# A change to a kernel

A Trainium2 kernel in Tile. Each change is traced through the code before it is run; then its result is given, and at the end why.

## The inputs

From the reference program:

~~~python
D_MODEL = 2048
BATCH = 1
SEQ = 256
DEPTH = 2
HEAD_DIM = 128
ROT_DIM = HEAD_DIM // 4
ROPE_THETA = 500000.0
NORM_EPS = 1e-6
D_FF = 4 * D_MODEL
D_PLE = 256
N_A_LAYERS = DEPTH // 2
N_B_LAYERS = DEPTH - N_A_LAYERS
QBLOCK = 128
NEG_INF = -1e30
FORCE_SCORE = 1e9
TINY = 1e-20
DILATED_GROUPS = ((128, 1), (512, 4), (2048, 16))
HEADS_PER_GROUP_A = D_MODEL // (2 * HEAD_DIM)
NSA_HEADS = D_MODEL // HEAD_DIM
NSA_KV_GROUPS = 4
CMP_LEN = 32
CMP_STRIDE = 16
CMP_HIDDEN = 2 * HEAD_DIM
SLC_LEN = 64
SLC_TOP_N = 16
WIN_LEN = 512
N_NSA_BRANCH = 3
kernel_name = "yoco_dilated_nsa_hybrid"
_drawn_inputs = setup_inputs
def setup_inputs(seed: int = 0) -> dict:
    key = jax.random.key(seed)
    ks = jax.random.split(key, 24)
    f32 = jnp.float32
    def nrm(k, shape, fan_in, scale=1.0):
        return jax.random.normal(k, shape, f32) * (scale * fan_in ** -0.5)
    def gain(k, shape):
        return 1.0 + 0.02 * jax.random.normal(k, shape, f32)
    GA = len(DILATED_GROUPS)
    a_in_cols = 3 * GA * HEADS_PER_GROUP_A * HEAD_DIM
    a_out_rows = HEADS_PER_GROUP_A * HEAD_DIM
    b_q_cols = NSA_HEADS * HEAD_DIM + N_NSA_BRANCH * NSA_HEADS
    kv_cols = 6 * NSA_KV_GROUPS * HEAD_DIM
    return {
        "x": jax.random.normal(ks[0], (BATCH, SEQ, D_MODEL), f32),
        "p": jax.random.normal(ks[1], (DEPTH, BATCH, SEQ, D_PLE), f32),
        "a_w_in": nrm(ks[2], (N_A_LAYERS, D_MODEL, a_in_cols), D_MODEL),
        "a_w_out": nrm(ks[3], (N_A_LAYERS, a_out_rows, D_MODEL), a_out_rows),
        "b_w_qg": nrm(ks[4], (N_B_LAYERS, D_MODEL, b_q_cols), D_MODEL),
        "b_w_out": nrm(ks[5], (N_B_LAYERS, NSA_HEADS * HEAD_DIM, D_MODEL), NSA_HEADS * HEAD_DIM),
        "kv_norm_g": gain(ks[6], (D_MODEL,)),
        "w_kv_shared": nrm(ks[7], (D_MODEL, kv_cols), D_MODEL),
        "cmp_pe_k": 0.1 * jax.random.normal(ks[8], (CMP_LEN, HEAD_DIM), f32),
        "cmp_w1_k": nrm(ks[9], (CMP_LEN * HEAD_DIM, CMP_HIDDEN), CMP_LEN * HEAD_DIM),
        "cmp_w2_k": nrm(ks[10], (CMP_HIDDEN, HEAD_DIM), CMP_HIDDEN, 2.0),
        "cmp_pe_v": 0.1 * jax.random.normal(ks[11], (CMP_LEN, HEAD_DIM), f32),
        "cmp_w1_v": nrm(ks[12], (CMP_LEN * HEAD_DIM, CMP_HIDDEN), CMP_LEN * HEAD_DIM),
        "cmp_w2_v": nrm(ks[13], (CMP_HIDDEN, HEAD_DIM), CMP_HIDDEN, 2.0),
        "attn_norm_g": gain(ks[14], (DEPTH, D_MODEL)),
        "mlp_norm_g": gain(ks[15], (DEPTH, D_MODEL)),
        "mlp_w1": nrm(ks[16], (DEPTH, D_MODEL, D_FF), D_MODEL),
        "mlp_w2": nrm(ks[17], (DEPTH, D_FF, D_MODEL), D_FF, 0.5),
        "ple_norm_g": gain(ks[18], (DEPTH, D_MODEL)),
        "ple_w_gate": nrm(ks[19], (DEPTH, D_MODEL, D_MODEL), D_MODEL),
        "ple_w_proj": nrm(ks[20], (DEPTH, D_PLE, D_MODEL), D_PLE, 0.5),
        "final_norm_g": gain(ks[21], (D_MODEL,)),
    }
def setup_inputs(seed=0):
    import zlib
    import numpy as np
    out = dict(_drawn_inputs(seed))
    spreads = {}
    factors = {'kv_norm_g': 6.148,
     'cmp_pe_k': 4.098,
     'attn_norm_g': 6.448,
     'mlp_norm_g': 3.634,
     'ple_norm_g': 64.0,
     'final_norm_g': 7.596,
     'cmp_pe_v': 8.0}
    for name, (base, spread) in spreads.items():
        noise = np.random.default_rng([zlib.crc32(name.encode()), seed]).standard_normal(out[name].shape)
        drawn = base * np.exp(spread * noise) if base else spread * noise
        out[name] = __import__('jax').numpy.asarray(drawn.astype(out[name].dtype))
    for name, factor in factors.items():
        out[name] = (out[name] * factor).astype(out[name].dtype)
    return out
~~~

## The kernel

This version passes the check below. Parts that the changes do not touch are left out, as marked.

~~~python
import math
from contextlib import ExitStack
import numpy as np
import concourse.bass as bass
import concourse.tile as tile
from concourse import mybir
from concourse._compat import with_exitstack
F32 = mybir.dt.float32
F32R = mybir.dt.float32r
AF = mybir.ActivationFunctionType
ALU = mybir.AluOpType
P = 128
D = 2048
T = 256
KT = D // P
DH = 128
EPS = 1e-6
SCALE = DH ** -0.5
NEG = -1e30
TINY = 1e-20
HA = 8
NGA = 3
HB = 16
GB = 4
NFB = 4
CH = 1024
ROPE_SWAP = [(j + 16) % 32 for j in range(32)]
DMA_AHEAD = 7
SPLIT_AHEAD = 3
RAW_BUFS, HI_BUFS, LO_BUFS = 4, 6, 5
G_ATTN, G_MLP, G_PLE, G_KV, G_FIN = 0, 2, 4, 6, 7
def f32(ap):
    return ap.bitcast(F32)
class Program:
    def __init__(self):
        self.steps, self.active, self.waiting, self.after = [], [], [], []
    def op(self, fn):
        self.steps.append((None, fn))
    def chunk(self, src, fn):
        self.steps.append((src, fn))
    def collect(self, fn):
        kept, self.steps = self.steps, []
        fn()
        got, self.steps = self.steps, kept
        return got
    def advance(self):
        started, self.waiting = self.waiting, []
        going = []
        for g in self.active + started:
            try:
                (self.after if next(g) == "tensor" else going).append(g)
            except StopIteration:
                pass
        self.active = going
    def finish_tensor(self):
        after, self.after = self.after, []
        for g in after:
            self.begin(g)
    def until(self, cond):
        for _ in range(100):
            if cond():
                return
            self.advance()
            self.finish_tensor()
        raise RuntimeError("a step waits for what no earlier step makes")
    def begin(self, g):
        try:
            next(g)
            self.active.append(g)
        except StopIteration:
            pass
    def run(self, load, copy, sub):
        srcs = [s for s, _ in self.steps if s is not None]
        raw, hi, lo = {}, {}, {}
        loaded = at = copied = subbed = 0
        for src, fn in self.steps:
            if src is None:
                g = fn()
                if g is not None:
                    self.begin(g)
                continue
# ... lines 82 to 90 left out
            while copied < loaded and copied <= at + ahead + (ahead > 0):
                hi[copied] = copy(copied, raw[copied])
                copied += 1
            while subbed < copied and subbed <= at + ahead:
                lo[subbed] = sub(subbed, raw.pop(subbed), hi[subbed])
                subbed += 1
            if not starting:
                self.advance()
            self.waiting += fn(hi.pop(at), lo.pop(at)) or []
            self.finish_tensor()
            at += 1
        self.until(lambda: not self.active and not self.waiting)
@with_exitstack
def kernel_body(ctx: ExitStack, tc: tile.TileContext, a: dict, out: bass.AP):
# ... lines 105 to 107 left out
    const = ctx.enter_context(tc.tile_pool(name="const", bufs=1))
    xpool = ctx.enter_context(tc.tile_pool(name="x", bufs=1))
    stat = ctx.enter_context(tc.tile_pool(name="stat", bufs=2))
    tmp = ctx.enter_context(tc.tile_pool(name="tmp", bufs=2))
    xap = ctx.enter_context(tc.tile_pool(name="xa", bufs=KT))
    wpool = ctx.enter_context(tc.tile_pool(name="w", bufs=4))
    pspool = ctx.enter_context(tc.tile_pool(name="ps", bufs=1, space=bass.MemoryType.PSUM))
    cur = {}
    def open_pool(key):
        es = ExitStack()
        cur[key] = es.enter_context(tc.tile_pool(name=key, reuse_waits="tile", bufs=1))
        cur[key + "/es"] = es
    def close_pool(key):
        cur.pop(key)
        cur.pop(key + "/es").close()
    def bank():
        return pspool.tile([P, 512], F32, tag="mm", name="mm", bufs=4)
    def banks2():
        return pspool.tile([P, 2, 512], F32, tag="at", name="at", bufs=2)
    gains = const.tile([P, 8, KT], F32, name="gains")
    nc.scalar.dma_start(gains, a["gains"])
    xp = [xpool.tile([P, 2 * T], F32, name=f"x{j}") for j in range(KT // 2)]
    x = [xp[k // 2][:, k % 2 * T:(k % 2 + 1) * T] for k in range(KT)]
    ones = const.tile([P, P], F32, name="ones")
    nc.vector.memset(ones, 1.0)
    ident = const.tile([P, P], F32, name="ident")
    ropeC = const.tile([32, T], F32, name="ropeC")
    ropeS = const.tile([32, T], F32, name="ropeS")
    pair = const.tile([P, 64], F32, name="pair")
    warm = const.tile([P, 1], F32, name="warm")
    nc.scalar.copy(warm, ones[:, :1])
    def load_x(j, half=None):
        c = slice(0, 2 * T) if half is None else slice(half * T, (half + 1) * T)
        nc.sync.dma_start(xp[j][:, c], a["xT"][:, j * 2 * T:(j + 1) * 2 * T][:, c])
    def load(n, src):
        t = wpool.tile([P, CH], F32, tag="raw", name="raw", bufs=RAW_BUFS)
        for c in pieces(n):
            nc.sync.dma_start(t[:, c], src[:, c])
        if n < KT // 2 - 1:
            load_x(n + 1)
        return t
    def pieces(n):
        return [slice(0, CH // 2), slice(CH // 2, CH)] if n == 0 else [slice(0, CH)]
    def copy(n, t):
        hi = wpool.tile([P, CH], F32R, tag="hi", name="whi", bufs=HI_BUFS)
        for c in pieces(n):
            nc.scalar.copy(hi[:, c], t[:, c])
        return hi
    def sub(n, t, hi):
        lo = wpool.tile([P, CH], F32R, tag="lo", name="wlo", bufs=LO_BUFS)
        for c in pieces(n):
            nc.vector.tensor_sub(lo[:, c], t[:, c], f32(hi)[:, c])
        return lo
    class Norm:
        def __init__(self):
            self.acc, self.n, self.done, self.r = None, 0, 0, None
        def square(self, k, eng=None):
            s = stat.tile([P, T], F32, tag="acc", name="acc") if self.n == 0 else \
                tmp.tile([P, T], F32, tag="sq", name="sq", bufs=3)
            if self.n == 0:
                self.acc = s
            if eng is None:
                nc.scalar.activation(s, x[k], AF.Square)
            else:
                eng.tensor_mul(s, x[k], x[k])
            self.n += 1
            return s
        def add(self, s, eng=None):
            if s is not self.acc:
                (eng or nc.vector).tensor_add(self.acc, self.acc, s)
            self.done += 1
        def column(self, parts):
            ps = banks2()[:, 0, :] if parity[0] else bank()
            for j in range(2):
                for i, p in enumerate(parts):
                    nc.tensor.matmul(ps[:, j:j + 1], p[:, j * P:(j + 1) * P], ones[:, :1],
                                     start=i == 0, stop=i == len(parts) - 1)
            return ps
        def root(self, ps):
            self.v, self.z = (stat.tile([P, 2], F32, tag=n, name=n) for n in ("sv", "sz"))
            nc.vector.tensor_scalar(self.v, ps[:, :2], 1.0 / D, EPS, op0=ALU.mult, op1=ALU.add)
            nc.scalar.activation(self.z, self.v, AF.Sqrt)
        def invert(self):
            v, z = self.v, self.z
            y, r = (stat.tile([P, 2], F32, tag=n, name=n) for n in ("sy", "col"))
            nc.vector.reciprocal(y, z)
            nc.vector.tensor_mul(z, y, y)
            nc.vector.scalar_tensor_tensor(z, z, -0.5, v, op0=ALU.mult, op1=ALU.mult)
            nc.vector.scalar_tensor_tensor(r, z, 1.5, y, op0=ALU.add, op1=ALU.mult)
            self.diag = stat.tile([P, T], F32, tag="diag", name="diag", bufs=1)
            for j in range(2):
                nc.vector.tensor_scalar_mul(self.diag[:, j * P:(j + 1) * P], ident, r[:, j:j + 1])
            self.col = r
        def spread(self, ps):
            nc.tensor.matmul(ps[:, 128:128 + T], ones, self.diag, start=True, stop=True)
            return ps[:, 128:128 + T]
        def factor(self, roped=False):
            while self.done < KT:
                yield
            yield "tensor"
# ... lines 208 to 215 left out
            r = stat.tile([P, T], F32, tag="sr", name="sr", bufs=1)
            nc.scalar.copy(r, rp)
            if roped:
                yield
                self.rc = stat.tile([P, T], F32, tag="rc", name="rc", bufs=1)
                self.rs = stat.tile([32, T], F32, tag="rs", name="rs", bufs=1)
# ... lines 222 to 226 left out
        def rb(self):
            return self.r
    def split_hi(k, gi):
        t = xap.tile([P, 2 * T], F32R, tag="xa", name="xa")
        nc.scalar.activation(t[:, :T], x[k], AF.Identity, scale=gains[:, gi, k:k + 1])
        return t
    def split_lo(t, k, gi):
        nc.vector.scalar_tensor_tensor(t[:, T:], x[k], gains[:, gi, k:k + 1], f32(t[:, :T]),
                                       op0=ALU.mult, op1=ALU.subtract)
    def split_x(k, gi, to):
        t = split_hi(k, gi)
        yield
        split_lo(t, k, gi)
        to[k] = t
    def renorm(k, gi, to, norm):
        t = split_hi(k, gi)
        s = norm.square(k)
        yield
        split_lo(t, k, gi)
        to[k] = t
        norm.add(s)
    def have(acts, k):
        prog.until(lambda: acts[k] is not None)
        return acts[k]
    def mm_tile(ps, hi, lo, col, rhs, first, last):
        nc.tensor.matmul(ps, hi[:, col:col + P], rhs, start=first, stop=False)
        nc.tensor.matmul(ps[:, :T], lo[:, col:col + P], rhs[:, :T], start=False, stop=last)
    def sum_halves(ps):
        s = tmp.tile([P, T], F32, tag="es", name="es", bufs=4)
        nc.scalar.copy(s, ps[:, :T])
        t = tmp.tile([P, T], F32, tag="et", name="et", bufs=7)
        nc.vector.tensor_add(t, ps[:, T:], s)
        return t
    parity = [0]
    def four_banks():
        parity[0] ^= 1
        if parity[0]:
            return [bank() for _ in range(4)]
        return [p[:, i, :] for p in (banks2(), banks2()) for i in range(2)]
    def delayed(g, n):
        for _ in range(n):
            yield
        yield from g
    def quad(src, nk, acts, done, hooks=None, single_ring=False, late=False):
        st = []
        for c in range(nk // 2):
            def step(hi, lo, c=c):
                if c == 0:
                    st.extend([bank() for _ in range(4)] if single_ring else four_banks())
                for i in range(2):
                    have(acts, 2 * c + i)
                for f in range(4):
                    for i in range(2):
                        k = 2 * c + i
                        mm_tile(st[f], hi, lo, i * 512 + f * P, acts[k], k == 0, k == nk - 1)
                if c < nk // 2 - 1:
                    return []
                return [delayed(done(f, st[f]), f // 2 if late else 0) for f in range(4)]
            prog.chunk(src(c), step)
            for fn in (hooks or {}).get(c, ()):
                prog.op(fn)
    def single(src, acts, done, mid=(), ring=bank, one_half=False):
        st = []
        for c in range(2):
            def step(hi, lo, c=c):
                if c == 0:
                    st.append(ring())
                for i in range(8):
                    k = 8 * c + i
                    if one_half:
                        xg, ps = have(acts, k), st[0][:, :T]
                        wh, wl = hi[:, i * P:(i + 1) * P], lo[:, i * P:(i + 1) * P]
                        nc.tensor.matmul(ps, wh, xg[:, :T], start=k == 0, stop=False)
                        nc.tensor.matmul(ps, wh, xg[:, T:], start=False, stop=False)
                        nc.tensor.matmul(ps, wl, xg[:, :T], start=False, stop=k == KT - 1)
                        continue
                    mm_tile(st[0], hi, lo, i * P, have(acts, k), k == 0, k == KT - 1)
                return [done(st[0])] if c else []
            prog.chunk(src(c), step)
            if c == 0:
                for fn in mid:
                    prog.op(fn)
    def token_major(src, acts, done, hooks=None, ring=bank):
        st = []
        for c in range(KT // 2):
            def step(hi, lo, c=c):
                if c == 0:
                    if ring is bank:
                        st.extend([bank(), bank()])
                    else:
                        b = banks2()
                        st.extend([b[:, 0, :], b[:, 1, :]])
                for i in range(2):
                    k = 2 * c + i
                    xg = have(acts, k)
                    wh, wl = hi[:, i * 512:(i + 1) * 512], lo[:, i * 512:(i + 1) * 512]
                    for j in range(2):
                        xh, xl = xg[:, j * P:(j + 1) * P], xg[:, T + j * P:T + (j + 1) * P]
                        nc.tensor.matmul(st[j], xh, wh, start=k == 0, stop=False)
                        nc.tensor.matmul(st[j], xl, wh, start=False, stop=False)
                        nc.tensor.matmul(st[j], xh, wl, start=False, stop=k == KT - 1)
                return [done(j, st[j]) for j in range(2)] if c == KT // 2 - 1 else []
            prog.chunk(src(c), step)
            for fn in (hooks or {}).get(c, ()):
                prog.op(fn)
    def to_head(ps, norm, dst, roped, mark, late=0):
        t = sum_halves(ps)
        for _ in range(1 + late):
            yield
        while norm.r is None:
            yield
        if callable(dst):
            dst = dst()
        if not roped:
            nc.vector.tensor_mul(dst, t, norm.rb)
        else:
            sh = tmp.tile([32, T], F32, tag="rsh", name="rsh", bufs=2)
            nc.vector.stream_shuffle(sh, t[:32, :], ROPE_SWAP)
            nc.vector.tensor_mul(dst, t, norm.rc)
            nc.vector.tensor_mul(sh, sh, norm.rs)
            nc.vector.tensor_add(dst[:32, :], dst[:32, :], sh)
        mark()
    def split_to(dst, src):
        nc.scalar.copy(dst[:, :T], src)
        yield
        nc.vector.tensor_sub(dst[:, T:], src, f32(dst[:, :T]))
    def add_to_x(k, ps):
        nc.vector.tensor_add(x[k], ps[:, :T], x[k])
        nc.vector.tensor_add(x[k], ps[:, T:], x[k])
    def new_x():
        return [None] * KT
    def out_proj(src, nk, oT, gi, to, norm, hooks, single_ring):
        for q in range(4):
            def done(f, ps, q=q):
                add_to_x(4 * q + f, ps)
                yield
                yield from renorm(4 * q + f, gi, to, norm)
            quad(lambda c, q=q: src[q * (nk // 2) + c], nk, oT, done, hooks if q == 0 else None,
                 single_ring and q == 0, True)
            if q == 0 and single_ring:
                prog.op(lambda: parity.__setitem__(0, 1))
    def mlp(layer, xg, norm, to, norm2):
        for b in range(NFB):
            h = [None] * 16
            for q in range(4):
                def done(f, ps, q=q, h=h):
                    t = sum_halves(ps)
                    yield
                    while norm.r is None:
                        yield
                    nc.vector.scalar_tensor_tensor(t, t, 0.0, norm.rb, op0=ALU.max, op1=ALU.mult)
                    yield
                    nc.scalar.activation(t, t, AF.Square)
                    ht = cur["h"].tile([P, 2 * T], F32R, tag="h", name="h", bufs=20)
                    yield from split_to(ht, t)
                    h[4 * q + f] = ht
                base = layer * 128 + (b * 4 + q) * 8
                quad(lambda c, base=base: a["w1"][base + c], KT, xg, done,
                     {4: [norm.factor]} if b == 0 and q == 0 else None, late=True)
            for q in range(4):
                def done(f, ps, q=q, b=b):
                    k = 4 * q + f
                    add_to_x(k, ps)
                    if b == NFB - 1:
                        yield
                        yield from renorm(k, G_PLE + layer, to, norm2)
                base = layer * 128 + (b * 4 + q) * 8
                quad(lambda c, base=base: a["w2"][base + c], 16, h, done, late=True)
    def load_p(layer, to):
        for k in range(2):
            s = cur["h"].tile([P, T], F32, tag="ps", name="ps", bufs=2)
            nc.gpsimd.dma_start(s, a["pT"][layer][:, k * T:(k + 1) * T])
            t = cur["h"].tile([P, 2 * T], F32R, tag="pg", name="pg", bufs=2)
            yield
            yield from split_to(t, s)
            to[k] = t
    def ple(layer, pg, xg, norm, nxt, norm2, last):
        pj = [None] * KT
        def last_gate(ps):
            k = KT - 1
            prog.until(lambda: norm2.done == k)
            t = tmp.tile([P, T], F32, tag="et", name="et", bufs=7)
            nc.vector.tensor_mul(t, ps[:, :T], norm.rb)
            nc.scalar.activation(t, t, AF.Sigmoid)
            nc.scalar.activation(warm, ones[:, :1], AF.Sqrt)
            nc.vector.tensor_mul(t, t, pj[k])
            nc.vector.tensor_add(x[k], x[k], t)
            s = norm2.square(k, nc.vector)
            col = norm2.column([norm2.acc, s])
            norm2.root(col)
            nc.scalar.activation(x[k], x[k], AF.Identity, scale=gains[:, G_FIN, k:k + 1])
            norm2.invert()
            r = norm2.spread(col)
            for i, (k0, n) in enumerate([(0, 1), (1, 1)] + [(2 * j, 2) for j in range(1, KT // 2)]):
                y = xp[k0 // 2][:, k0 % 2 * T:(k0 % 2 + n) * T]
                y3 = y.rearrange("p (n t) -> p n t", t=T)
                nc.vector.tensor_mul(y3, y3, r[:, None, :].to_broadcast([P, n, T]))
                (nc.sync, nc.scalar)[i % 2].dma_start(out[:, k0 * T:(k0 + n) * T], y)
            return
            yield
        def gate_done(k, ps):
            t = sum_halves(ps)
            for _ in range(k % 4 // 2):
                yield
            while norm.r is None:
                yield
            nc.vector.tensor_mul(t, t, norm.rb)
            yield
            nc.scalar.activation(t, t, AF.Sigmoid)
            yield
            nc.vector.tensor_mul(t, t, pj[k])
            nc.vector.tensor_add(x[k], x[k], t)
            yield
            if last or k < 12:
                s = norm2.square(k)
                if last:
                    nc.scalar.activation(x[k], x[k], AF.Identity, scale=gains[:, G_FIN, k:k + 1])
                yield
                norm2.add(s)
            else:
                yield from renorm(k, G_KV, nxt, norm2)
        for q in range(4):
            def proj_done(f, ps, q=q):
                s = tmp.tile([P, T], F32, tag="es", name="es", bufs=4)
                nc.scalar.copy(s, ps[:, :T])
                t = cur["h"].tile([P, T], F32, tag="pj", name="pj", bufs=8)
                nc.vector.tensor_add(t, ps[:, T:], s)
                pj[4 * q + f] = t
                return
                yield
            quad(lambda c, q=q: a["w_proj"][layer * 4 + q], 2, pg, proj_done)
            hooks = {4: [norm.factor]} if q == 0 else {}
            if q == 3 and not last:
                for c in range(6):
                    hooks[c] = [lambda k=k: split_x(k, G_KV, nxt) for k in (2 * c, 2 * c + 1)]
            if q == 3 and last:
                for f in range(4):
                    single(lambda c, f=f: a["w_gl"][2 * f + c], xg,
                           (lambda ps, k=12 + f: gate_done(k, ps)) if f < 3 else last_gate,
                           ring=lambda: banks2()[:, 0, :], one_half=f == 3)
            else:
                quad(lambda c, q=q: a["w_gate"][layer * 32 + q * 8 + c], KT, xg,
                     lambda f, ps, q=q: gate_done(4 * q + f, ps), hooks)
    n_a0, n_m0, n_p0, n_b1, n_m1, n_p1, n_fin = (Norm() for _ in range(7))
    x_a0, x_m0, x_p0, x_kv, x_a1, x_m1, x_p1 = (new_x() for _ in range(7))
    def start0():
        load_x(0, 0)
        load_x(0, 1)
        open_pool("A")
        pa = cur["A"]
        cur["mA0"] = pa.tile([P, NGA * P], F32, name="mA0")
        cur["mA1"] = pa.tile([P, NGA * T], F32, name="mA1")
    def tables():
        nc.sync.dma_start(ident, a["ident"])
        nc.sync.dma_start(ropeC, a["ropeC"])
        nc.sync.dma_start(ropeS, a["ropeS"])
        nc.sync.dma_start(cur["mA0"], a["mA0"])
        nc.sync.dma_start(cur["mA1"], a["mA1"])
    prog.op(start0)
    def start_x(k):
        return split_x(k, G_ATTN, x_a0)
    prog.op(lambda: start_x(0))
    prog.op(lambda: start_x(1))
    def square_pair(j):
        pa = cur["A"]
        if j == 0:
            cur["sum2"] = pa.tile([P, NGA * (P + T)], F32, name="p", tag="p")[:, :2 * T]
        total = cur["sum2"]
        s = pa.tile([P, 2 * T], F32, tag="v1", name="v1", bufs=3) if j else total
        nc.scalar.activation(s, xp[j], AF.Square)
        yield
        if j:
            nc.vector.tensor_add(total, total, s)
        if j == KT // 2 - 1:
            n_a0.acc = stat.tile([P, T], F32, tag="acc", name="acc")
            nc.vector.tensor_add(n_a0.acc, total[:, :T], total[:, T:])
            n_a0.done = KT
    qk, va, ready = {}, {}, {}
    oT = [None] * HA
    def qk_done(h, i, ps):
        if i == 0:
            qk[h] = cur["A"].tile([P, 6 * T], F32, tag="qk", name="qk", bufs=2)
            ready[h] = 0
        def mark():
            ready[h] += 1
        yield from to_head(ps, n_a0, qk[h][:, i * T:(i + 1) * T], True, mark)
    def v_done(u, j, ps):
        while n_a0.r is None:
            yield
        v = cur["A"].tile([P, 512], F32, tag="v1", name="v1", bufs=3) if j else \
            cur["A"].tile([P, 2, 512], F32R, tag="v0", name="v0", bufs=3)
        col = n_a0.col[:, j:j + 1]
        nc.scalar.activation(v if j else v[:, 0], ps, AF.Identity, scale=col)
        if not j:
            yield
            nc.vector.scalar_tensor_tensor(v[:, 1], ps, col, f32(v[:, 0]), op0=ALU.mult, op1=ALU.subtract)
        va[u, j] = v
    sm = {}
    def a_scores(h):
        prog.until(lambda: ready.get(h) == 6)
        sb = banks2()
        flat, s0 = sb.rearrange("p a b -> p (a b)"), bank()
        for g in range(NGA):
            q, k = qk[h][:, g * T:(g + 1) * T], qk[h][:, (3 + g) * T:(4 + g) * T]
            nc.tensor.matmul(s0[:, g * P:(g + 1) * P], q[:, :P], k[:, :P], start=True, stop=True)
            nc.tensor.matmul(flat[:, g * T:(g + 1) * T], q[:, P:], k, start=True, stop=True)
        yield
        pa = cur["A"]
        p = pa.tile([P, NGA * (P + T)], F32, tag="p", name="p")
        s4 = pa.tile([P, 4], F32, tag="s4", name="s4", bufs=2)
        lo, parts = 0, []
        for j, (src, mask) in enumerate(((s0, cur["mA0"]), (flat, cur["mA1"]))):
            w = mask.shape[1]
            parts.append(p[:, lo:lo + w])
            nc.vector.tensor_tensor_reduce(out=parts[j], in0=src[:, :w], in1=mask, scale=-SCALE, scalar=3e38,
                                           op0=ALU.add, op1=ALU.min, accum_out=s4[:, j:j + 1])
            lo += w
        yield
        for j, d in enumerate(parts):
            nc.scalar.activation(d, d, AF.Exp, bias=s4[:, j:j + 1], scale=-1.0, accum_out=s4[:, 2 + j:3 + j])
        yield
        nc.vector.reciprocal(s4[:, 2:4], s4[:, 2:4])
        for j, d in enumerate(parts):
            nc.vector.tensor_scalar_mul(d, d, s4[:, 2 + j:3 + j])
        sm[h] = p
    def a_transpose(h):
        prog.until(lambda: h in sm)
        p = sm.pop(h)
        sb = banks2()
        flat, t0 = sb.rearrange("p a b -> p (a b)"), bank()
        w = NGA * P
        for g in range(NGA):
            nc.tensor.transpose(flat[:, g * T:g * T + P], p[:, g * P:(g + 1) * P], ident)
            nc.tensor.transpose(flat[:, g * T + P:(g + 1) * T], p[:, w + g * T:w + g * T + P], ident)
        for g in range(NGA):
            nc.tensor.transpose(t0[:, g * P:(g + 1) * P], p[:, w + g * T + P:w + (g + 1) * T], ident)
        yield
        pt = cur["A"].tile([P, NGA, 2, T], F32R, tag="pt", name="pt", bufs=2)
        pl = cur["A"].tile([P, w], F32, tag="pl", name="pl", bufs=2)
        early = flat[:, :NGA * T].rearrange("p (g t) -> p g t", g=NGA)
        nc.scalar.copy(pt[:, :, 0, :], early)
        nc.scalar.copy(pl, t0[:, :w])
        yield
        nc.vector.tensor_sub(pt[:, :, 1, :], early, f32(pt[:, :, 0, :]))
        sm[h, "T"] = pt, pl
    def a_pv(h, wide=False):
        units = {divmod(3 * h + g, 4)[0] for g in range(NGA)}
        prog.until(lambda: (h, "T") in sm and all((u, j) in va for u in units for j in range(2)))
        pt, pl = sm.pop((h, "T"))
        pv = (banks2()[:, 0, :] if wide else bank())[:, :T]
        for g in range(NGA):
            u, c = divmod(3 * h + g, 4)
            c = slice(c * P, (c + 1) * P)
            if g:
                nc.tensor.matmul(pv[:, P:], va[u, 1][:, c], pl[:, g * P:(g + 1) * P], start=False, stop=False)
            for vp, pp in ((0, 0), (0, 1), (1, 0)):
                nc.tensor.matmul(pv, va[u, 0][:, vp, c], pt[:, g, pp, :], start=g == vp == pp == 0,
                                 stop=g == NGA - 1 and vp == 1)
            if g == 0:
                nc.tensor.matmul(pv[:, P:], va[u, 1][:, c], pl[:, :P], start=False, stop=False)
        yield
        o = cur["A"].tile([P, 2 * T], F32R, tag="oT", name="oT", bufs=HA)
        yield from split_to(o, pv)
        oT[h] = o
    def v_unit(u, hooks=None, ring=bank):
        token_major(lambda c: a["w_v"][u * 8 + c], x_a0, lambda j, ps: v_done(u, j, ps), hooks, ring)
    hooks = {c: [lambda k=k: start_x(k) for k in (2 * c + 2, 2 * c + 3)] for c in range(7)}
    hooks[4].append(tables)
    v_unit(0, hooks, banks2)
    prog.op(lambda: nc.vector.tensor_add(pair, ident[:, :64], ident[:, 64:]) and None)
    for h in range(HA):
        for i in range(6):
            single(lambda c, h=h, i=i: a["w_qk"][(h * 6 + i) * 2 + c], x_a0,
                   lambda ps, h=h, i=i: qk_done(h, i, ps),
                   [lambda h=h: a_scores(h - 1)] if h and i == 1 else
                   [lambda h=h: a_transpose(h - 1)] if h and i == 3 else
                   [lambda i=i: square_pair(2 * i)] if not h and i < 4 else ())
            if not h and i < 4:
                prog.op(lambda i=i: square_pair(2 * i + 1))
            if not h and i == 3:
                prog.op(lambda: n_a0.factor(True))
            if 0 < h < HA - 1 and i == 4:
                prog.op(lambda h=h: a_pv(h - 1))
# ... lines 610 to 615 left out
    out_proj(a["w_oA"], HA, oT, G_MLP, x_m0, n_m0,
             {0: [lambda: a_pv(HA - 2, True)], 1: [lambda: a_pv(HA - 1, True)]}, True)
    prog.op(lambda: close_pool("A"))
    prog.op(lambda: open_pool("h"))
    p0, p1 = [None] * 2, [None] * 2
    prog.op(lambda: load_p(0, p0))
    mlp(0, x_m0, n_m0, x_p0, n_p0)
    ple(0, p0, x_p0, n_p0, x_kv, n_b1, False)
    kvt, zt = {}, {}
    def start1():
        while x_kv[KT - 1] is None or n_b1.r is None:
            yield
        close_pool("h")
# ... lines 629 to 634 left out
        kvt["vc"] = pb.tile([P, GB * DH], F32R, name="vc")
        nc.gpsimd.memset(f32(kvt["vc"]), 0.0)
        kvt["m0"] = pb.tile([P, P], F32, name="m0")
        kvt["m1"] = pb.tile([P, T], F32, name="m1")
        kvt["mc"] = pb.tile([P, 2, 2, 16], F32, name="mc")
# ... lines 640 to 642 left out
        kvt["gs"] = pb.tile([P, 2, 64], F32, name="gs")
        for j in range(2):
            kvt["pc", j] = pb.tile([P, P], F32R, name=f"pc{j}")
            kvt["pcT", j] = pb.tile([P, T], F32R, name=f"pcT{j}")
            for n in ("pc", "pcT"):
                nc.gpsimd.memset(f32(kvt[n, j]), 0.0)
        for n in ("w2_k", "w2_v"):
            zt[n] = pb.tile([P, 2, DH], F32, name=n)
            nc.gpsimd.dma_start(zt[n], a[n])
        for n in ("rcC", "rcS"):
            zt[n] = pb.tile([64, 32], F32, name=n)
# ... lines 654 to 656 left out
        for n in ("rk", "rv"):
            zt[n] = pc.tile([P, GB * T], F32, name=n)
        for j in range(2):
            zt["z", j] = pc.tile([P, 8, 2, GB, 16], F32R, name=f"z{j}")
            nc.gpsimd.memset(f32(zt["z", j]), 0.0)
        for n in ("pe_k", "pe_v"):
            zt[n] = pc.tile([P, 32], F32, name=n)
            nc.gpsimd.dma_start(zt[n], a[n])
    KW = 16 + 2 * T
    def k_or_o():
        return cur["O"].tile([P, 2 * KW], F32R, tag="ko", name="ko", bufs=HB // 2)
    def kt(g, part):
        return kvt["k", g][:, part * KW:(part + 1) * KW]
    def kt_blocks(g, part, i):
        return kt(g, part)[:, 16:].rearrange("p (j n t) -> p j n t", j=2, n=2)[:, :, i, :]
    def raw_quad(n, i, hooks=None):
        def done(f, ps):
            def mark():
                ready[n] = ready.get(n, 0) + 1
            yield from to_head(ps, n_b1, lambda: zt[n][:, f * T:(f + 1) * T], False, mark, f)
        quad(lambda c: a["w_kv"][i * 8 + c], KT, x_kv, done, hooks)
    def key_quad(n, i, which, hooks=None):
        def done(f, ps):
            t = tmp.tile([P, T], F32, tag="et", name="et", bufs=7)
            yield from to_head(ps, n_b1, t, True, lambda: None, 2 * f)
            t2 = t.rearrange("p (j t) -> p j t", j=2)
            yield
            nc.scalar.copy(kt_blocks(f, 0, which), t2)
            yield
            nc.vector.tensor_sub(kt_blocks(f, 1, which), t2, f32(kt_blocks(f, 0, which)))
            ready[n] = ready.get(n, 0) + 1
        quad(lambda c: a["w_kv"][i * 8 + c], KT, x_kv, done, hooks)
    def value_unit(n, i, hooks=None):
        def done(j, ps):
            col = n_b1.col[:, j:j + 1]
            if (n, 0) not in kvt:
                value_tiles(n, cur["S"])
            if j:
                nc.scalar.activation(kvt[n, 1], ps, AF.Identity, scale=col)
            else:
                v = kvt[n, 0]
                nc.scalar.activation(v[:, 0], ps, AF.Identity, scale=col)
                yield
                nc.vector.scalar_tensor_tensor(v[:, 1], ps, col, f32(v[:, 0]), op0=ALU.mult, op1=ALU.subtract)
            ready[n, j] = True
        token_major(lambda c: a["w_kv"][i * 8 + c], x_kv, done, hooks, banks2)
    def z_group(n, b):
        prog.until(lambda: ready.get("r" + n) == GB)
        raw, pe, z = zt["r" + n], zt["pe_" + n], zt["z", b % 2]
        zf = cur["C"].tile([P, GB, 15, 8], F32, tag="zf", name="zf", bufs=2)
# ... lines 707 to 713 left out
        for g in range(GB):
            nc.scalar.copy(h4[:, g], zf[:, g])
        yield
        for g in range(GB):
            nc.vector.tensor_sub(l4[:, g], zf[:, g], f32(h4[:, g]))
        ready["z", n, b] = True
    def compress(n, ring, then):
        st = []
        for c in range(8):
            def step(hi, lo, c=c):
                b = c // 2
                prog.until(lambda: ("z", n, b) in ready)
                z = zt["z", b % 2]
                if c == 0:
                    st.append(ring()[:, :256])
                for i in range(4):
                    zl = z[:, 4 * (c % 2) + i].rearrange("p a g n -> p (a g n)")
                    cols = slice(i * 256, (i + 1) * 256)
                    nc.tensor.matmul(st[0], zl, hi[:, cols], start=c == 0 and i == 0, stop=False)
                    nc.tensor.matmul(st[0], zl, lo[:, cols], start=False, stop=c == 7 and i == 3)
                return [gelu(n, st[0])] if c == 7 else []
            prog.chunk(a["w_c1"][(0 if n == "k" else 8) + c], step)
            if c % 2 == 1:
# ... lines 737 to 739 left out
    def gelu(n, ps):
        s = tmp.tile([P, T], F32, tag="et", name="et", bufs=7)
        nc.scalar.copy(s, ps)
        yield
        yield "tensor"
        y = bank()[:64, :256]
        nc.tensor.matmul(y, pair, s, start=True, stop=True)
        yield
        t = tmp.tile([64, T], F32, tag="et", name="et", bufs=7)
        u = tmp.tile([64, T], F32, tag="et", name="et", bufs=7)
# ... lines 750 to 758 left out
        yield "tensor"
        ps = bank()
        for k in range(2):
            nc.tensor.transpose(ps[:, k * 64:(k + 1) * 64], u[:, k * P:(k + 1) * P], ident[:64, :64])
        yield
        if n == "k":
            uT = cur["B"].tile([P, P], F32, name="uT", tag="uT", bufs=1)
            nc.scalar.copy(uT, ps[:, :P])
        else:
            uT = cur["B"].tile([P, 8, 3, 16], F32, name="uT3")
            nc.scalar.copy(uT, ps[:, :P].rearrange("p (b n) -> p b n", n=16)[:, :, None, :]
                           .to_broadcast([P, 8, 3, 16]))
        yield
        yield "tensor"
        yield from (comp_k(uT) if n == "k" else comp_v(uT))
    def comp_k(uT):
        ps = bank()
        for k in range(2):
            nc.tensor.matmul(ps[:64, :DH], uT[:, k * 64:(k + 1) * 64], zt["w2_k"][:, k, :],
                             start=k == 0, stop=k == 1)
        yield
        kc = cur["B"].tile([64, DH], F32, name="kc")
        nc.scalar.mul(kc, ps[:64, :DH], 0.5)
        yield
        w = cur["B"].tile([64, 32], F32, name="kcr")
# ... lines 784 to 788 left out
        yield "tensor"
        ps = bank()
        nc.tensor.transpose(ps[:, :64], kc, ident[:64, :64])
        yield
        for g in range(GB):
            nc.scalar.copy(kt(g, 0)[:, :16], ps[:, 16 * g:16 * g + 16])
        yield
        for g in range(GB):
            nc.vector.tensor_sub(kt(g, 1)[:, :16], ps[:, 16 * g:16 * g + 16], f32(kt(g, 0)[:, :16]))
        ready["kc"] = True
    def comp_v(uT):
        ps = bank()
        for g in range(GB):
            for k in range(2):
                nc.tensor.matmul(ps[:48, g * DH:(g + 1) * DH], uT[:, 4 * k + g].rearrange("p a n -> p (a n)"),
                                 zt["w2_v"][:, k, :], start=k == 0, stop=k == 1)
        yield
        v = kvt["vc"]
        nc.scalar.mul(v[:48], ps[:48, :], 0.5)
        yield
        nc.vector.scalar_tensor_tensor(v[32:48], ps[32:48, :], 0.5, f32(v[32:48]), op0=ALU.mult, op1=ALU.subtract)
        ready["vc"] = True
    def zipped(one, two):
        for i in range(max(len(one), len(two))):
            prog.steps += one[i] if i < len(one) else []
            prog.steps += two[i] if i < len(two) else []
    def by_chunk(steps):
        out = []
        for s in steps:
            if s[0] is not None:
                out.append([])
            out[-1].append(s)
        return out
    def both(f, g):
        zipped(by_chunk(prog.collect(f)), by_chunk(prog.collect(g)))
    key_quad("ks", 2, 0, {4: [lambda: n_b1.factor(True)], 7: [start1]})
    key_quad("kw", 4, 1)
    raw_quad("rk", 0)
    raw_quad("rv", 1, {5: [lambda: z_group("k", 0)], 6: [lambda: z_group("k", 1)]})
    both(lambda: compress("k", bank, "v"), lambda: value_unit("vs", 3))
    both(lambda: compress("v", bank, None),
         lambda: value_unit("vw", 5, {c: [lambda k=k: split_x(k, G_ATTN + 1, x_a1) for k in (2 * c, 2 * c + 1)]
                                      for c in range(8)}))
    def value_tiles(n, pool):
        kvt[n, 0] = pool.tile([P, 2, GB * DH], F32R, name=n + "0")
        kvt[n, 1] = pool.tile([P, GB * DH], F32, name=n + "1")
    def start_heads():
        close_pool("C")
        open_pool("S")
    prog.op(start_heads)
    def pt_tile():
        return cur["S"].tile([P, 6 * T], F32R, tag="pt", name="pt", bufs=1)
    def q_tile():
        return cur["S"].tile([P, 2 * T], F32R, tag="qT", name="qT", bufs=1)
    def gates(hi, lo):
        def go():
            hi3, lo3 = (f32(t).rearrange("p (k c) -> p k c", c=64) for t in (hi, lo))
            w = []
            for t in (pt_tile(), q_tile()):
                t4 = t.rearrange("p (k a c) -> p k a c", a=2, c=64)
                k0 = len(w)
                w += [t[:, k * P:(k + 1) * P] for k in range(t4.shape[1])]
                nc.scalar.copy(t4[:, :, 0, :], hi3[:, k0:len(w)])
                nc.vector.tensor_copy(t4[:, :, 1, :], lo3[:, k0:len(w)])
            yield
            yield "tensor"
            ps = bank()
            for k in range(KT):
                nc.tensor.matmul(ps, w[k], have(x_a1, k),
# ... lines 858 to 861 left out
            yield "tensor"
            ps = bank()
            for j in range(2):
                nc.tensor.matmul(ps[:, j * 64:(j + 1) * 64], t[:, j * P:(j + 1) * P], pair, start=True, stop=True)
            yield
            for j in range(2):
# ... lines 868 to 870 left out
            for j in range(2):
                g = kvt["gs"][:, j, :HB]
                nc.vector.tensor_scalar_mul(g, g, kvt["mc"][:, 1, j, 0:1])
            ready["gs"] = True
        return [go()]
    prog.chunk(a["w_g"], gates)
    qT = {}
    def q_done(h, ps):
        t = sum_halves(ps)
        sh = tmp.tile([32, T], F32, tag="rsh", name="rsh", bufs=2)
        nc.vector.stream_shuffle(sh, t[:32, :], ROPE_SWAP)
        nc.vector.tensor_mul(t, t, n_b1.rc)
        nc.vector.tensor_mul(sh, sh, n_b1.rs)
        nc.vector.tensor_add(t[:32, :], t[:32, :], sh)
        yield
        d = q_tile()
        nc.scalar.copy(d[:, :T], t)
        nc.vector.tensor_sub(d[:, T:], t, f32(d[:, :T]))
        qT[h] = d
    def b_scores(h, ring=bank):
        prog.until(lambda: h in qT and "kc" in ready)
        g = h // 4
        q = qT.pop(h)
        first = ring()
        if ring is not bank:
            first = first[:, 0, :]
        sc = banks2().rearrange("p a b -> p (a b)")
        n0 = 16 + T
        lo0 = 512 - n0
        for qp, kp, go, end in ((0, 0, True, False), (1, 0, False, False), (0, 1, False, True)):
            q0, q1 = (q[:, qp * T + j * P:qp * T + (j + 1) * P] for j in range(2))
            nc.tensor.matmul(first[:, :n0], q0, kt(g, kp)[:, :n0], start=go, stop=end)
# ... lines 903 to 905 left out
        ps = cur["S"]
        p = ps.tile([P, 3 * T], F32, tag="p", name="p", bufs=2)
        nm = ps.tile([P, 6], F32, tag="nm", name="nm", bufs=3)
        sums = ps.tile([P, 3, 2], F32, tag="sums", name="sums", bufs=3)
        ce = ps.tile([P, 32], F32, tag="ce", name="ce", bufs=3)
        pc = kvt["pc", h % 2].rearrange("p (j a n) -> p j a n", j=2, n=16)
        two = lambda t: t.rearrange("p (j t) -> p j t", j=2)
        late = sc[:, lo0 + 16:lo0 + 16 + 2 * T].rearrange("p (j n t) -> p j n t", j=2, n=2)
# ... lines 914 to 919 left out
        for i, dst, src, mask in parts:
# ... lines 921 to 924 left out
        for i, dst, src, mask in parts:
# ... lines 926 to 942 left out
    def b_transpose(h):
# ... lines 944 to 946 left out
        tr = banks2().rearrange("p a b -> p (a b)")
        for i, src in enumerate((p[:, :P], p[:, T:T + P], p[:, P:T], p[:, 2 * T:2 * T + P],
                                 p[:, T + P:2 * T], p[:, 2 * T + P:], f32(pc))):
# ... lines 950 to 952 left out
        pl = cur["S"].tile([P, T], F32, tag="pl", name="pl", bufs=1)
# ... lines 954 to 962 left out
    pairs = {}
    def b_pv(h, wide=False):
        prog.until(lambda: ("bT", h) in sm and "vc" in ready)
        g = h // 4
# ... lines 967 to 987 left out
    hooks = {0: [lambda: b_pv(HB - 4, True), lambda: b_transpose(HB - 3)],
             1: [lambda: b_scores(HB - 1, banks2)],
             2: [lambda: b_pv(HB - 3, True), lambda: b_transpose(HB - 2)],
             4: [lambda: b_pv(HB - 2, True), lambda: b_transpose(HB - 1)],
             5: [lambda: b_pv(HB - 1, True)]}
# ... lines 993 to 1001 left out
def _quads(w):
    k, n = w.shape
    return w.reshape(k // 256, 2, P, n // 512, 512).transpose(3, 0, 2, 1, 4).reshape(-1, P, CH)
def _singles(w):
    n = w.shape[1] // P
    return w.reshape(2, 8, P, n, P).transpose(3, 0, 2, 1, 4).reshape(-1, P, CH)
def _feature_major(v):
    k = v.shape[1]
    return v.T.reshape(k // P, P, -1).transpose(1, 0, 2).reshape(P, -1)
def _tables():
# ... lines 1012 to 1014 left out
    def cs(pos):
        ang = pos.astype(f)[:, None] * inv[None, :]
        c, s = np.cos(ang).astype(f), np.sin(ang).astype(f)
        return np.concatenate([c, c], 1), np.concatenate([-s, s], 1)
# ... lines 1019 to 1021 left out
    c, s = cs(np.tile(cmp_pos, GB))
# ... lines 1023 to 1032 left out
    both = np.stack([np.where(vc, 0.0, NEG), vc]).astype(f)
# ... lines 1034 to 1063 left out
def kernel(**inputs):
# ... lines 1065 to 1071 left out
    args = {n: nc.dram_tensor(f"in_{n}", v.shape, _mybir.dt.from_np(v.dtype), kind="ExternalInput").ap()
            for n, v in laid.items()}
    out = nc.dram_tensor("out_0", (P, KT * T), F32, kind="ExternalOutput").ap()
# ... lines 1075 to 1080 left out
~~~

## The check

Each version is built for the chip and then run in the instruction-level simulator with its race detector on. The run must end, and the outputs must be finite and agree with the reference within bounds. A version can fail by a data race, a semaphore race, a deadlock, NaN or inf, wrong values, a read of memory that it has not written, or a refusal by the build. The simulator fills memory that was never written with NaN and refuses most reads of bytes that still belong to an earlier tile. Tile gives a tile its slot at its first write; tiles of one tag take their slots in the order in which the code first writes them, while other ready work may be reordered; a deadlock over slots is found when the kernel is built. The race detector takes semaphore waits and drains, with what follows from them, as order. Queue order serves between TensorE's matmuls and transposes, except in the row-tile case below; on another engine it does not order a compute instruction's write after an earlier compute instruction's read, whatever the distance. It also counts as data races, when nothing orders them, two engines on one PSUM bank and 32-partition quadrant, reads included; two matmuls from different row tiles of one tiling mode into one bank and quadrant; and two Pool instructions in which different Q7 cores both read or both write the same 16 partitions, the cores being counted from each operand's start partition. A wait on an engine's compute instruction covers its earlier compute instructions. Most reads of SBUF or PSUM bytes last written under another tensor's name are refused, padding included.

## Change 1, to the kernel above

~~~diff
--- before.py
+++ after.py
@@ -306,16 +306,22 @@
             if c == 0:
                 for fn in mid:
                     prog.op(fn)
-    def token_major(src, acts, done, hooks=None, ring=bank):
+    def two_banks(mm):
+        if mm:
+            return [bank(), bank()]
+        b = banks2()
+        return [b[:, 0, :], b[:, 1, :]]
+    def token_major(src, acts, done, hooks=None, ring=bank, whole=False):
         st = []
         for c in range(KT // 2):
             def step(hi, lo, c=c):
                 if c == 0:
-                    if ring is bank:
-                        st.extend([bank(), bank()])
+                    if whole:
+                        parity[0] ^= 1
+                        st.extend([parity[0], two_banks(parity[0])])
+                        st[:] = st[1] + st[:1]
                     else:
-                        b = banks2()
-                        st.extend([b[:, 0, :], b[:, 1, :]])
+                        st.extend(two_banks(ring is bank))
                 for i in range(2):
                     k = 2 * c + i
                     xg = have(acts, k)
@@ -325,7 +331,9 @@
                         nc.tensor.matmul(st[j], xh, wh, start=k == 0, stop=False)
                         nc.tensor.matmul(st[j], xl, wh, start=False, stop=False)
                         nc.tensor.matmul(st[j], xh, wl, start=False, stop=k == KT - 1)
-                return [done(j, st[j]) for j in range(2)] if c == KT // 2 - 1 else []
+                if c < KT // 2 - 1:
+                    return []
+                return [done(*st)] if whole else [done(j, st[j]) for j in range(2)]
             prog.chunk(src(c), step)
             for fn in (hooks or {}).get(c, ()):
                 prog.op(fn)
@@ -366,6 +374,37 @@
             if q == 0 and single_ring:
                 prog.op(lambda: parity.__setitem__(0, 1))
     def mlp(layer, xg, norm, to, norm2):
+        def down(b, q, ps0, ps1, mm):
+            c = slice(q * 512, (q + 1) * 512)
+            if b == q == 0:
+                cur["y"] = cur["h"].tile([P, 2, D], F32, name=f"y{layer}")
+            y = cur["y"]
+            for j, ps in enumerate((ps0, ps1)):
+                if b:
+                    nc.vector.tensor_add(y[:, j, c], ps, y[:, j, c])
+                else:
+                    nc.scalar.copy(y[:, j, c], ps)
+            if b < NFB - 1:
+                return
+            yield
+            yield "tensor"
+            tr = two_banks(mm)
+            for f in range(4):
+                for j in range(2):
+                    k = 4 * q + f
+                    nc.tensor.transpose(tr[f // 2][:, (f % 2 * 2 + j) * P:(f % 2 * 2 + j + 1) * P],
+                                        y[:, j, k * P:(k + 1) * P], ident)
+            yield
+            for i in range(2):
+                nc.vector.tensor_add(xp[2 * q + i], tr[i], xp[2 * q + i])
+            for i in range(2):
+                yield
+                both = [renorm(4 * q + 2 * i + f, G_PLE + layer, to, norm2) for f in range(2)]
+                for g in both:
+                    next(g)
+                yield
+                for g in both:
+                    next(g, None)
         for b in range(NFB):
             h = [None] * 16
             for q in range(4):
@@ -384,14 +423,9 @@
                 quad(lambda c, base=base: a["w1"][base + c], KT, xg, done,
                      {4: [norm.factor]} if b == 0 and q == 0 else None, late=True)
             for q in range(4):
-                def done(f, ps, q=q, b=b):
-                    k = 4 * q + f
-                    add_to_x(k, ps)
-                    if b == NFB - 1:
-                        yield
-                        yield from renorm(k, G_PLE + layer, to, norm2)
                 base = layer * 128 + (b * 4 + q) * 8
-                quad(lambda c, base=base: a["w2"][base + c], 16, h, done, late=True)
+                token_major(lambda c, base=base: a["w2"][base + c], h,
+                            lambda ps0, ps1, mm, b=b, q=q: down(b, q, ps0, ps1, mm), whole=True)
     def load_p(layer, to):
         for k in range(2):
             s = cur["h"].tile([P, T], F32, tag="ps", name="ps", bufs=2)
~~~

### Trace

1. The diff, in its order.
   - `two_banks(mm)` is new: two `bank()` tiles (tag "mm", 4 slots) or one `banks2()` tile (tag "at", 2 slots of two banks).
   - `token_major` gains `whole`. It flips `parity[0]`, makes `st` `[ps0, ps1, parity]` and returns one generator.
   - `mlp` gains `down`: `y{layer}` [P, 2, D] F32 in pool "h", adds or copies from PSUM, fp32 transposes into `two_banks(mm)`, adds into `xp`, then `renorm`.
   - The w2 pass becomes `token_major(..., whole=True)` instead of `quad`.

2. Is the `st` juggling right? After `extend`, `st = [p, [b0, b1]]`. `st[:] = st[1] + st[:1]` gives `[b0, b1, p]`. `st[j]` for j = 0, 1 is a bank, and `done(*st)` matches `down(b, q, ps0, ps1, mm)`. Callers without `whole` get `two_banks(ring is bank)`, the same tiles as before. This is sound.

3. Do the w2 chunks fit the token-major reading? `_quads` lays a chunk out as (P, 2, 512): half i is rows k = 2c+i and columns q*512 onward. `wh = hi[:, i*512:(i+1)*512]` is that [128, 512] block. The stationary operand `xg[:, j*P:(j+1)*P]` is `h[k]`, F32R, with the hi part in 0..255 and lo in 256..511. The result is [token, 512 features], one 2 KiB bank, and k runs 0..15 with start at 0 and stop at 15. The numbers agree.

4. Values in `down`. At b = 0, `nc.scalar.copy(y[:, j, c], ps)` writes every byte of that slice; b = 1, 2, 3 add to it. `tr[f // 2]` receives column block (f % 2)*2 + j. For f = 0, 1 that is feature tile 4q+f in tr[0], ordered tile then token half. `xp[2q]` holds x[4q] and x[4q+1] with 256 tokens each, so `xp[2q+i] += tr[i]` matches. Each vector add has one PSUM input. The transposes use start=True groups in disjoint columns, and nothing accumulates there. `next(g)` runs the hi split and square, and `next(g, None)` runs the rest. Values close.

5. Space, in bytes per partition. The outer pools as printed:
   - const: 512*3 + 1024*2 + 256 + 32 = 3872
   - x: 16384
   - stat: 2048 + 256 + 4096 = 6400
   - tmp: 16384
   - xa: 32768
   - w: 15*4096 = 61440
   
   These sum to 137248. Pool "h" was 40960 + 2048 + 4096 + 8192 = 55296, and with y (16384) it is 71680. The total is 208928 against about 208 KiB. Pool "A" adds to 1536 + 3072 + 4608 + 6144 + 12288 + 12288 + 64 + 12288 + 3072 + 16384 = 71744 over the same outer pools, already larger. Layer 0 fits; the reopening of "h" for layer 1 is among lines left out.

6. PSUM rings inside the w2 loop, b = 3. q = 0 takes ring R (two "mm" banks or one "at" tile), q = 1 takes the other ring R', q = 2 takes R, q = 3 takes R'. `down` for q = 0 runs its first part at the advance before q = 1, c = 0, yields "tensor" at the advance before c = 1, and issues transposes after the c = 1 matmuls. It takes the second half of R, while q = 1 uses R'. The adds into `xp` come at the following advance. For q = 0, 1, 2 the half ring is free.

7. The last trip: q = 3, b = 3. What follows it is not another w2 unit. Let its ring be S, with `mm` naming S, and number its c = 7 chunk N. `ple` then queues `quad(... w_proj ..., 2, pg, proj_done)`, which is nk // 2 = 1 chunk, followed by the gate quad of 8 chunks with `xg = x_p0`.
   - Chunk N: `waiting` gets `down`.
   - Chunk N+1: `advance` runs `down` to its first bare `yield`; y is added up. The projection step calls `four_banks`, parity flips, and it takes all of the other ring. Its `have` asks for `pg`, loaded long before, so no extra advance is due.
   - Chunk N+2: `advance` makes `down` yield "tensor", so it goes to `after`. The gate step at c = 0 calls `four_banks()` again; parity returns to `mm`, so it takes all of S: four "mm" tiles or both "at" tiles. `have(x_p0, 0)` and `have(x_p0, 1)` are met by q = 0. The four accumulations write their first matmuls. Only then does `finish_tensor` begin `down`, which calls `two_banks(mm)` on S.

8. Can the transposes get a slot? All slots of S are held by the gate's four accumulators, first written before the transposes. If S is "mm", `tr` needs a fifth and sixth tile of four slots. If it is "at", a third of two. Either parity gives the same picture. A slot returns only after `gate_done` evacuates, which follows the c = 7 matmul with stop at k = 15.

9. Does the gate's c = 7 depend on these transposes? Chunk c = 6 uses `acts[12]` and `acts[13]`, c = 7 uses 14 and 15. Those tiles come from `renorm(4 * q + 2 * i + f, ...)` for q = 3, in the same `down`, after `nc.vector.tensor_add(xp[2 * q + i], tr[i], ...)`, which reads the transposes. The circle is: transposes wait for slots of S; slots wait for gate evacuation; gate k = 12..15 waits for `renorm`; `renorm` waits for the transposes. Reordering ready work cannot break it, since first writes of one tag keep code order. TensorE order strengthens it: transposes stand in the queue ahead of gate c = 1.

10. Could an extra advance move the bank request ahead? Ops between N and N+2 carry no advance: no hook lies there, and the `factor` hook is at gate c = 4. Part of `run` (lines 82 to 90) is left out; `if not starting` is read as a start-of-kernel case, not as this point. The former w2 `done` took no bank after its accumulators, so nothing there had this wait.

11. Other hazards, briefly. `column` uses the ring opposite to `parity[0]`, and the number of flips per w2 pass stays four. `y` is written by ScalarE and VectorE and read by TensorE, with dependencies drawn on the tile. Neither adds a fault.

12. Weighing: layout, values and space close. The slot cycle at the seam between the last `down` and the first gate quad holds on every schedule and is found when the kernel is built, before any value is computed. The forecast is a deadlock over PSUM slots.

Verdict before the run: it deadlocks (chance of passing: 6 in 100).

### Result

The version deadlocked.

~~~text
DeadlockException: Deadlock detected!
Tile at_10636 (needed by I-10637, InstMatmult from kernel.py::395) is waiting for a slot of tag 'at' (without tag= or offset=, a tile's tag is its name) of pool 'ps' (bufs=2); all of that tag's slots are held by at_10618, at_10619.
Tile raw_10699 (needed by I-10700, InstDMACopy from kernel.py::145) is waiting for a slot of tag 'raw' (without tag= or offset=, a tile's tag is its name) of pool 'w' (bufs=4); all of that tag's slots are held by raw_10568, raw_10596, raw_10645, raw_10669.
If the tiles on a line above must be live at the same time, raise bufs= for their tag or give some of them another tag.
  line 1109, in kernel: with _tile.TileContext(nc) as tc:
~~~

## Trying a fix

Steps 7 to 9 found it: at_10618 and at_10619 are the first gate quad's tiles, at_10636 is `tr`, and raw_10699 only queues behind. The bare `yield` before `yield "tensor"` sets it off; a repair must write `tr` before the gate takes that ring.

~~~diff
--- before.py
+++ after.py
@@ -387,5 +387,4 @@
             if b < NFB - 1:
                 return
-            yield
             yield "tensor"
             tr = two_banks(mm)
~~~

`down` now yields "tensor" at chunk N+1, so its transposes follow the projection, which holds the other ring. `tr` takes the free half of its own ring, and the adds into `xp` stand before the gate's first matmuls. For q below 3 the next unit also uses the other ring. Both parities count out. The layer 1 space total rests on left-out lines and is the main remaining risk. Chance of passing: 85 in 100.

The patched version passed the check.

The run confirms that dropping the bare `yield` lets the build order every step and that the values agree, layer 1's space included; the version was not run on a chip. The patch cures the fault. It gives up one of the two chunks between the adds into `y` and the transposes, for each q. "must write `tr` before the gate takes that ring" is too strong: two slots of the other ring, which `proj_done` frees, would also end the circle.

## Why change 1 failed

The deciding rule is that slots of one tag go out in the order of first write, as the stated check says; reordering ready work cannot move the transposes ahead of the gate's first matmuls. The count of two slots for "at" comes from `banks2()`.

Before the change nothing here could close a circle: the w2 `done` only added its accumulators to `x` and ran `renorm`, so it freed PSUM slots and asked for none.

On a chip. The build stops while the instructions are being ordered, so no program exists and nothing reaches a chip.

The trace in hindsight. Steps 7 to 9 decided it. Step 8 left both parities open; the message settles "at", which a count of the flips from `parity.__setitem__(0, 1)` also gives: `out_proj` leaves `parity[0]` at 0, and each w1 or w2 pass flips it four times. The space totals in step 5, 137248, 71680, 208928 and 71744, recount the same.

Step 10 rested on the left-out part of `run`, read as a start-of-kernel case; the printed ids agree with that reading. The reopening of "h" for layer 1, left open in step 5, fits at least in the patched version, which passed.

To carry over. When a delayed step gains an allocation from a tag with few slots, follow it past the end of its own loop: find which tiles written earlier hold that tag's slots when the step resumes, and whether their release depends on that step's output.
